# A change to a kernel

A Trainium2 kernel in raw Bass. Each change is traced through the code before it is run; then its result is given, and at the end why.

## The inputs

From the reference program:

~~~python
D_MODEL = 1024
BATCH = 1
SEQ = 256
DEPTH = 2
CHUNK = 64
D_CONV = 1024
CONV_GROUPS = 16
CONV_WIDTH = 3
D_SSM = 512
SSM_GROUP = 16
N_SSM_GROUPS = D_SSM // SSM_GROUP
SSM_STATE = 64
N_BRANCH = 2
PROJ_WIDTH = 3 * D_CONV + D_SSM + N_BRANCH * D_MODEL
D_FF = 7 * D_MODEL // 2
N_EXPERTS = 8
TOP_K = 2
N_DENSE = (DEPTH + 1) // 2
N_MOE = DEPTH // 2
RMS_EPS = 1e-6
DT_MIN = 1e-3
DT_MAX = 1e-1
kernel_name = "hybrid_conv_s5_moe_encoder"
_drawn_inputs = setup_inputs
def setup_inputs(seed: int = 0) -> dict:
    key = jax.random.key(seed)
    ks = jax.random.split(key, 32)
    f32 = jnp.float32
    nrm = lambda k, shape, scale: jax.random.normal(k, shape, f32) * scale
    n_idx = jnp.arange(SSM_STATE, dtype=f32)
    ssm_a_re = -0.5 + nrm(ks[5], (DEPTH, N_SSM_GROUPS, SSM_STATE), 0.01)
    ssm_a_im = math.pi * n_idx + nrm(ks[6], (DEPTH, N_SSM_GROUPS, SSM_STATE), 0.01)
    ssm_log_dt = jax.random.uniform(ks[7], (DEPTH, N_SSM_GROUPS), f32,
                                    math.log(DT_MIN), math.log(DT_MAX))
    return {
        "x": nrm(ks[0], (BATCH, SEQ, D_MODEL), 1.0),
        "norm_mix": 1.0 + nrm(ks[1], (DEPTH, D_MODEL), 0.02),
        "w_in": nrm(ks[2], (DEPTH, D_MODEL, PROJ_WIDTH), D_MODEL ** -0.5),
        "b_in": nrm(ks[3], (DEPTH, PROJ_WIDTH), 0.02),
        "conv_w": nrm(ks[4], (DEPTH, CONV_WIDTH, D_CONV), CONV_WIDTH ** -0.5),
        "w_conv_out": nrm(ks[8], (DEPTH, D_CONV, D_MODEL), D_CONV ** -0.5),
        "ssm_a_re": ssm_a_re,
        "ssm_a_im": ssm_a_im,
        "ssm_log_dt": ssm_log_dt,
        "ssm_b_re": nrm(ks[9], (DEPTH, N_SSM_GROUPS, SSM_STATE, SSM_GROUP), (2 * SSM_GROUP) ** -0.5),
        "ssm_b_im": nrm(ks[10], (DEPTH, N_SSM_GROUPS, SSM_STATE, SSM_GROUP), (2 * SSM_GROUP) ** -0.5),
        "ssm_c_re": nrm(ks[11], (DEPTH, N_SSM_GROUPS, SSM_GROUP, SSM_STATE), SSM_STATE ** -0.5),
        "ssm_c_im": nrm(ks[12], (DEPTH, N_SSM_GROUPS, SSM_GROUP, SSM_STATE), SSM_STATE ** -0.5),
        "ssm_d": nrm(ks[13], (DEPTH, D_SSM), 1.0),
        "w_glu": nrm(ks[14], (DEPTH, D_SSM, 2 * D_MODEL), D_SSM ** -0.5),
        "w_o": nrm(ks[15], (DEPTH, D_MODEL, D_MODEL), D_MODEL ** -0.5),
        "norm_ffn": 1.0 + nrm(ks[16], (DEPTH, D_MODEL), 0.02),
        "dense_w_gate": nrm(ks[17], (N_DENSE, D_MODEL, D_FF), D_MODEL ** -0.5),
        "dense_w_up": nrm(ks[18], (N_DENSE, D_MODEL, D_FF), D_MODEL ** -0.5),
        "dense_w_down": nrm(ks[19], (N_DENSE, D_FF, D_MODEL), D_FF ** -0.5),
        "router_w": nrm(ks[20], (N_MOE, D_MODEL, N_EXPERTS), D_MODEL ** -0.5),
        "router_b": nrm(ks[21], (N_MOE, N_EXPERTS), 0.01),
        "moe_w_gate": nrm(ks[22], (N_MOE, N_EXPERTS, D_MODEL, D_FF), D_MODEL ** -0.5),
        "moe_w_up": nrm(ks[23], (N_MOE, N_EXPERTS, D_MODEL, D_FF), D_MODEL ** -0.5),
        "moe_w_down": nrm(ks[24], (N_MOE, N_EXPERTS, D_FF, D_MODEL), D_FF ** -0.5),
        "norm_final": 1.0 + nrm(ks[25], (D_MODEL,), 0.02),
    }
def setup_inputs(seed=0):
    import zlib
    import numpy as np
    out = dict(_drawn_inputs(seed))
    spreads = {}
    factors = {'ssm_a_re': 8.0, 'router_b': 3.848, 'norm_final': 2.802}
    for name, (base, spread) in spreads.items():
        noise = np.random.default_rng([zlib.crc32(name.encode()), seed]).standard_normal(out[name].shape)
        drawn = base * np.exp(spread * noise) if base else spread * noise
        out[name] = __import__('jax').numpy.asarray(drawn.astype(out[name].dtype))
    for name, factor in factors.items():
        out[name] = (out[name] * factor).astype(out[name].dtype)
    return out
~~~

## The kernel

This version passes the check below. Parts that the changes do not touch are left out, as marked.

~~~python
import concourse.bass as bass
from concourse import mybir
from contextlib import ExitStack
def hybrid_encoder_kernel(
    nc, x, norm_mix, w_in, b_in, conv_w, w_conv_out, ssm_a_re, ssm_a_im, ssm_log_dt,
    ssm_b_re, ssm_b_im, ssm_c_re, ssm_c_im, ssm_d, w_glu, w_o, norm_ffn,
    dense_w_gate, dense_w_up, dense_w_down, router_w, router_b,
    moe_w_gate, moe_w_up, moe_w_down, norm_final, out,
):
    F32, F32R, I32, U32 = mybir.dt.float32, mybir.dt.float32r, mybir.dt.int32, mybir.dt.uint32
    ALU, ACT, AX = mybir.AluOpType, mybir.ActivationFunctionType, mybir.AxisListType
    P = 128
    T = x.shape[1]
    D = x.shape[2]
    L = w_in.shape[0]
    KC = D // P
    TH = T // P
    F = dense_w_gate.shape[2]
    E = moe_w_gate.shape[1]
    NS = ssm_a_re.shape[2]
    G = ssm_a_re.shape[1]
    CG = ssm_b_re.shape[3]
    DS = G * CG
    NST = G * NS // P
    NU = DS // P
# ... lines 26 to 30 left out
    PV_ROWS = 120
    PV_DT = PV_ROWS
    PV_N = PV_ROWS + NST
# ... lines 34 to 36 left out
    INDEX = [KINDS[:s].count(k) for s, k in enumerate(KINDS)]
    AT = {(k, i): s for s, (k, i) in enumerate(zip(KINDS, INDEX))}
# ... lines 39 to 44 left out
    RAW, SPL = 6, 3
    BC_AT = [3, 2]
    BU_AT = [3 + 2 * q for q in range(8)]
    Y_AT = [7 + 2 * q for q in range(8)]
# ... lines 49 to 55 stand in the diff
    with ctx:
        def sb(name, shape, dt=F32):
            return ctx.enter_context(nc.sbuf_tensor(name, shape, dt))
        def sem(name):
# ... lines 60 to 63 left out
        FR = sb("fr", [P, 4 * 2048], F32R)
# ... lines 65 to 69 left out
        def v3(ap, a):
            return ap.rearrange("p (a n) -> p a n", a=a)
        hH, hL = v3(FR[:, 0:2048], KC), v3(FR[:, 2048:4096], KC)
        pH, pL = v3(FR[:, 4096:6144], KC), v3(FR[:, 6144:8192], KC)
        yH, yL = v3(FR[:, 0:1024], NU), v3(FR[:, 2048:3072], NU)
        fH, fL = v3(FR[:, 4096:5120], 4), v3(FR[:, 6144:7168], 4)
        xgH, xgL = v3(FR[:, 0:1024], KC), v3(FR[:, 1024:2048], KC)
        tH, tL = v3(FR[:, 2048:2560], 4), v3(FR[:, 2560:3072], 4)
        zeroR = FR[:, 3072:3200]
        xT = v3(take(2048), KC)
# ... lines 80 to 85 left out
        tmpD = take(512)
        tmpP = take(512)
        ytmp = take(768)
        BTr, BTi, CTr, CTi = (v3(take(512), NU) for _ in range(4))
        cT = v3(regC, KC)
        hf = cT
# ... lines 92 to 98 left out
        braw = [v3(regS[:, 256 * i:256 * i + 256], NST) for i in range(2)]
        craw = [v3(regS[:, 512 + 256 * i:768 + 256 * i], NU) for i in range(2)]
# ... lines 101 to 111 left out
        ident = sb("ident", [P, P])
        tri = sb("tri", [P, P])
        onesM = sb("ones", [P, P])
        iota = sb("iota", [P, P])
        par = sb("par", [P, 2])
        pid = sb("pid", [P, 1], I32)
        KL = L * NST
# ... lines 119 to 123 left out
        rw = sb("rw", [P, KC, E])
        nst = sb("nst", [P, 16])
        moe = sb("moe", [P, 64 + 16 * 8])
        rkI = v3(sb("rki", [P, 2 * 12])[:, :], 2)
        gI = v3(sb("gi", [P, 2 * 12])[:, :], 2)
        meta = sb("meta", [P, 4], I32)
        gcur = sb("gcur", [P, 2])
        gslot = sb("gslot", [P, 1])
        zb = sb("zb", [P, 12])
        ps = ctx.enter_context(nc.psum_tensor("ps", [P, 8, 512], F32))
        raw_full = [sem(f"raw_full{i}") for i in range(RAW)]
        hi_ready, lo_ready, unit_used = sem("hi_ready"), sem("lo_ready"), sem("unit_used")
        x_in, par_in, bc_in, out_done = sem("x_in"), sem("par_in"), sem("bc_in"), sem("out_done")
        late_in, zero_ready = sem("late_in"), sem("zero_ready")
        phase_ready, sq_sum, v_half = sem("phase_ready"), sem("sq_sum"), sem("v_half")
        consts = sem("consts")
        pool_chain, dve_chain, act_chain = sem("pool_chain"), sem("dve_chain"), sem("act_chain")
        ldt_ready = sem("ldt_ready")
        xt_ps, pv_ps, pv_ready, x_copied = sem("xt_ps"), sem("pv_ps"), sem("pv_ready"), sem("x_copied")
        bprep, cprep, bt_ps, ct_ps, bct_ready = (
            sem(n) for n in ("bprep", "cprep", "bt_ps", "ct_ps", "bct_ready"))
        sq_ready, stat_ps, diag_ready, bc_ps, hf_ready, hh_ready, hl_ready = (
            sem(n) for n in ("sq_ready", "stat_ps", "diag_ready", "bc_ps", "hf_ready", "hh_ready", "hl_ready"))
# ... lines 147 to 155 left out
        r_logit, r_diff, r_tanh, r_sel, r_rank, r_meta, ht_ps, ht_ready, xa_ps, acc_init = (
            sem(n) for n in ("r_logit", "r_diff", "r_tanh", "r_sel", "r_rank", "r_meta", "ht_ps",
                             "ht_ready", "xa_ps", "acc_init"))
        e_sel, e_pt_ps, e_pt, e_xg_ps, e_xgh, e_xgl = (
            sem(n) for n in ("e_sel", "e_pt_ps", "e_pt", "e_xg_ps", "e_xgh", "e_xgl"))
# ... lines 161 to 172 left out
        def split_hi(act, n0, rounds=None):
            slot, n = n0 % RAW, half_unit(n0, rounds)
            fills = 16 * (n0 // RAW + 1)
            act.wait_ge(raw_full[slot], fills if rounds is None else rounds * 16 + fills)
            if n0 >= SPL:
                act.wait_ge(unit_used, n - (SPL - 1))
            act.activation(whi[:, slot % SPL, :], raw[:, slot, :], ACT.Copy).then_inc(hi_ready, 1)
# ... lines 180 to 190 left out
        vst = v3(regU[:, 0:256], 2)
        def parameter_rows(eng, l):
            rows = [(PV_B, b_in[l], 44), (PV_NM, norm_mix[l], KC), (PV_NF, norm_ffn[l], KC), (PV_D, ssm_d[l], NU)]
            eng.dma_start(ytmp[0:NST, 2 * l:2 * l + 2], ssm_log_dt[l].rearrange("(r g) -> r g", g=2)).then_inc(par_in, 16)
# ... lines 195 to 197 left out
            for r0, src, k in rows:
                eng.dma_start(vst[r0:r0 + k, l, :], src.rearrange("(r p) -> r p", p=P)).then_inc(par_in, 16)
# ... lines 200 to 203 left out
        def _(sp):
# ... lines 205 to 255 left out
            sp.wait_ge(r_meta, 1)
# ... lines 257 to 261 left out
            for j in range(2):
                slot = (MOE0 + j) % RAW
                sp.wait_ge(lo_ready, n_over * ITEM + (MOE0 + E * ITEM + j - (RAW - 1)))
# ... lines 265 to 268 left out
            sp.wait_ge(out_done, 16 * TH)
        @block.gpsimd
        def _(pool):
            n_chain = [0]
            def link(ins):
                n_chain[0] += 1
                ins.then_inc(pool_chain, 1)
                pool.wait_ge(pool_chain, n_chain[0])
            def mark(ins):
                n_chain[0] += 1
                ins.then_inc(pool_chain, 1)
            pool.dma_start(xin, x[0].rearrange("(h p) d -> p h d", p=P)).then_inc(x_in, 16)
            link(pool.memset(ident[:, :], 0.0))
            pool.affine_select(out=ident[:, :], in_=ident[:, :], compare_op=ALU.not_equal, fill=1.0,
                               base=0, pattern=[[-1, P]], channel_multiplier=1).then_inc(consts, 1)
            pool.memset(onesM[:, :], 1.0).then_inc(consts, 1)
            link(pool.memset(tri[:, :], 1.0))
            pool.affine_select(out=tri[:, :], in_=tri[:, :], compare_op=ALU.is_gt, fill=0.0,
                               base=0, pattern=[[1, P]], channel_multiplier=-1).then_inc(consts, 1)
            pool.iota(iota[:, :], pattern=[[1, P]], base=0, channel_multiplier=0,
                      allow_small_or_imprecise_dtypes=True).then_inc(consts, 1)
            pool.iota(pid[:, :], pattern=[[0, 1]], base=0, channel_multiplier=1).then_inc(consts, 1)
# ... lines 291 to 303 left out
            def double(l, k, m0, m1):
                w = 1 << k
                m = min(m1 - m0, 256 // w)
                for t0 in range(m0, m1, m):
                    ts = slice(t0, t0 + m)
                    er = pwr[:, k, l * NST + t0:l * NST + t0 + m].unsqueeze(2).to_broadcast([P, m, w])
                    ei = pwi[:, k, l * NST + t0:l * NST + t0 + m].unsqueeze(2).to_broadcast([P, m, w])
# ... lines 311 to 314 left out
                    mark(pool.tensor_tensor(s1, c0, ei, ALU.mult))
                    mark(pool.tensor_tensor(ta, s0, ei, ALU.mult))
                    link(pool.tensor_tensor(tb, s0, er, ALU.mult))
# ... lines 318 to 333 stand in the diff
                    pool.wait_ge(rot_done, 8 * l)
                link(pool.memset(cosT[:, :, 0:1], 1.0))
                link(pool.memset(sinT[:, :, 0:1], 0.0))
                NH = NST // 2
                for k in range(7):
                    if k > 0:
                        power(l, k)
                    if k < 4:
                        double(l, k, 0, NST)
# ... lines 343 to 345 left out
                pool.nop().then_inc(tab_ready, 1)
                rest = [[(4, NH, NST)], [(5, NH, NST)], [(6, NH, NH + 4)], [(6, NH + 4, NST)]]
                double(l, *rest[0][0])
                if l:
                    for (piece,) in rest[1:]:
                        double(l, *piece)
                    pool.nop().then_inc(tab_ready, 1)
                    norm_sums(2 * l)
                for q in range(8):
# ... lines 355 to 373 left out
                    if l == 0 and q < 3:
                        double(l, *rest[q + 1][0])
                        if q == 2:
                            pool.nop().then_inc(tab_ready, 1)
                if l + 1 < L:
                    pool.wait_ge(y_ps, 8 * (l + 1))
                    for i, (w, c) in enumerate(((ssm_b_re, ssm_c_re), (ssm_b_im, ssm_c_im))):
                        pool.dma_start(braw[i], w[l + 1].rearrange("(m g) n c -> (g n) m c", g=2)).then_inc(late_in, 16)
                        pool.dma_start(craw[i], c[l + 1].rearrange("(j g) c n -> (g c) j n", j=NU)).then_inc(late_in, 16)
                if l + 1 == L:
                    pool.wait_ge(y_ps, 8 * L)
                    pool.dma_start(gfin, norm_final.rearrange("(a n) -> a n", a=1).to_broadcast([P, D])).then_inc(late_in, 16)
# ... lines 386 to 393 left out
                norm_sums(2 * l + 1)
            pool.wait_ge(yl_ready, L)
            pool.memset(zeroR.bitcast(F32), 0.0).then_inc(zero_ready, 1)
        @block.scalar
        def _(act):
            n_chain = [0]
            def link(ins):
                n_chain[0] += 1
# ... lines 402 to 412 stand in the diff
                        act.wait_ge(x_copied, i + 1)
                    elif v == 2:
                        act.wait_ge(f_out, i + 1)
                    else:
                        wait_for(act, psum_free(v // 2, AT["w", i]))
                    act.activation(cT[:, 2 * i:2 * i + 2, :], xT[:, 2 * i:2 * i + 2, :], ACT.Square).then_inc(sq_ready, 1)
            def norm_hi(v):
                for i in range(4):
                    act.wait_ge(hf_ready, 4 * v + i + 1)
                    act.activation(hH[:, 2 * i:2 * i + 2, :], hf[:, 2 * i:2 * i + 2, :], ACT.Copy).then_inc(hh_ready, 1)
            def mixer(l):
                base = BASE[l]
                g0 = l * 10
                def early(s):
# ... lines 427 to 430 left out
                    if kind == "G":
# ... lines 432 to 434 left out
                        ins = act.activation(zg, ps[:, b0:b0 + 2, :].rearrange("p a n -> p (a n)"), ACT.Tanh, scale=0.5)
                        ins.then_inc(free_act, 1)
                        wait_for(act, psum_free(l, s))
                        act.activation(zg, zg, ACT.Copy, scale=0.5, bias=0.5).then_inc(gate_ready, 1)
# ... lines 439 to 456 left out
                    if kind in ("gc", "gs"):
                        wait_for(act, psum_free(l, s))
                        dst = (cT if kind == "gc" else gsT)[:, 2 * i:2 * i + 2, :]
                        act.activation(dst, dst, ACT.Copy, scale=0.5, bias=0.5).then_inc(gate_ready, 1)
                def late(s):
                    kind, i = KINDS[s], INDEX[s]
                    if kind == "b":
                        wait_for(act, psum_free(l, s))
                        act.activation(pH[:, 2 * i:2 * i + 2, :], gsT[:, 2 * i:2 * i + 2, :], ACT.Copy).then_inc(ph_ready, 1)
                    if kind == "V":
                        for j in range(2):
                            act.wait_ge(m_ready, 4 * l + 2 * i + j + 1)
                            t = 4 * i + 2 * j
                            act.activation(pH[:, t:t + 2, :], gsT[:, t:t + 2, :], ACT.Copy).then_inc(mh_ready, 1)
                for s in range(NSTEP + 1):
# ... lines 472 to 475 left out
                    if s < NSTEP:
                        split_hi(act, base + s + 2)
                    if s > 0 and s != AT["w", 0]:
                        late(s - 1)
                    if s in GELU_AT:
                        gi = GELU_AT.index(s)
                        act.wait_ge(gin_ready, 2 * l + gi + 1)
                        link(act.activation(ytmp[:, 0:512], ytmp[:, 0:512], ACT.Tanh, scale=0.7978845608028654))
                        act.activation(ytmp[:, 0:512], ytmp[:, 0:512], ACT.Copy, scale=0.5, bias=0.5).then_inc(gact_ready, 1)
                    if s == YSPLIT_AT:
                        act.wait_ge(gelu_done, 2 * (l + 1))
                        act.wait_ge(unit_used, base + AT["gs", 3] + 1)
                        act.activation(yH, uT, ACT.Copy).then_inc(yh_ready, 1)
# ... lines 489 to 497 stand in the diff
            norm_hi(1)
            n0 = NSTEP
            def f_tanh_step(blk, i, n):
                act.wait_ge(unit_used, n + 1)
                act.activation(tgF[:, i, :], ps[:, i, :], ACT.Tanh, scale=0.5).then_inc(f_tanh, 1)
            def f_hi_step(blk, i):
                act.wait_ge(f_hid, blk * 2 + (i + 1))
                act.activation(fH[:, 2 * i:2 * i + 2, :].rearrange("p a n -> p (a n)"), hbF[:, i, :], ACT.Copy).then_inc(f_hi, 1)
            def ffn_slot(blk, r, j):
# ... lines 507 to 509 left out
                split_hi(act, n0 + 4 + j + 2, r)
# ... lines 511 to 514 left out
            for j, (name, i) in enumerate(HEAD_STEPS):
                if j in (1, 2):
                    f_tanh_step(0, j - 1, n0 + j - 1)
                split_hi(act, n0 + j + 2)
# ... lines 519 to 523 left out
            for j in range(2):
                split_hi(act, n0 + ITEM + j)
                if j == 0:
                    f_hi_step(NB - 1, 1)
            norm_squares(2)
            norm_hi(2)
            mixer(1)
            norm_squares(3)
# ... lines 532 to 545 stand in the diff
                m = item * ITEM + MOE0
                def tanh_step(q, n):
                    act.wait_ge(unit_used, n)
                    act.activation(tgM, ps[:, 0, :], ACT.Tanh, scale=0.5).then_inc(e_tanh, 1)
                def thi_step(q):
                    act.wait_ge(e_t_ps, q + 1)
                    act.activation(FR[:, 2048:2560], ps[:, 2, :], ACT.Copy).then_inc(e_thi, 1)
                for j in range(4):
                    if j == 1:
                        act.wait_ge(e_pt_ps, item + 1)
                        act.activation(PT, ps[:, 7, 0:256], ACT.Copy).then_inc(e_pt, 1)
                        act.activation(gslot[:, :], ps[:, 7, 256:257], ACT.Copy).then_inc(e_pt, 1)
                    if j == 2:
                        tanh_step(item * NB, m + 2)
                    split_hi(act, MOE0 + j + 2, item * NB)
                with act.Fori(0, NB - 1) as r:
                    mm = m + r * 6
                    for j in range(6):
# ... lines 564 to 567 left out
                        split_hi(act, MOE0 + j + 6, item * NB + r)
                thi_step(item * NB + (NB - 1))
                act.wait_ge(e_xg_ps, item + 2)
                act.activation(FR[:, 0:1024], ps[:, 5:7, :].rearrange("p a n -> p (a n)"), ACT.Copy).then_inc(e_xgh, 1)
# ... lines 572 to 575 left out
                act.activation(ysc, ps[:, 3:5, :].rearrange("p a n -> p (a n)"), ACT.Copy,
                               scale=gslot[:, 0:1]).then_inc(e_y, 1)
            act.wait_ge(e_acc, n_over * 4 + 4 * E)
# ... lines 579 to 581 left out
        def _(dve):
            n_chain = [0]
            def link(ins):
                n_chain[0] += 1
                ins.then_inc(dve_chain, 1)
                dve.wait_ge(dve_chain, n_chain[0])
            def mark(ins):
                n_chain[0] += 1
                ins.then_inc(dve_chain, 1)
                return n_chain[0]
            def tt(o, a, b, op):
                return dve.tensor_tensor(o, a, b, op)
            def stt(o, a, s, b, op0, op1):
                return dve.scalar_tensor_tensor(out=o, in0=a, scalar=s, in1=b, op0=op0, op1=op1)
            def ts(o, a, s1, op0, s2=None, op1=None):
                if op1 is None:
                    return dve.tensor_scalar(o, a, s1, None, op0)
                return dve.tensor_scalar(o, a, s1, s2, op0, op1)
            MUL, ADD, SUB = ALU.mult, ALU.add, ALU.subtract
# ... lines 601 to 608 left out
            dve.wait_ge(consts, 5)
            dve.wait_ge(par_in, 16 * 8 * L)
            ldx = ytmp[0:NST, 64:64 + L * P].rearrange("p (l g n) -> p (l g) n", l=L, g=2)
            dve.tensor_copy(ldx, ytmp[0:NST, 0:2 * L].unsqueeze(2).to_broadcast([NST, 2 * L, P // 2])).then_inc(ldt_ready, 1)
            dve.wait_ge(pv_ps, 1)
# ... lines 614 to 623 left out
            sn, cs = p2[:, 0:KL], p2[:, KL:w2]
# ... lines 625 to 702 left out
            def prepare_bc(l):
# ... lines 704 to 706 left out
                if l == 0:
                    dve.wait_ge(bc_in, 16 * 6)
# ... lines 709 to 720 left out
                dve.nop().then_inc(bprep, 1)
# ... lines 722 to 728 left out
                dve.nop().then_inc(cprep, 1)
# ... lines 730 to 737 left out
            def norm(v):
                if v == 2:
                    for i in range(4):
                        dve.wait_ge(unit_used, BASE[1])
                        dve.tensor_copy(xT[:, 2 * i:2 * i + 2, :].rearrange("p a n -> p (a n)"), ps[:, 4 + i, :]).then_inc(f_out, 1)
# ... lines 743 to 748 left out
                dve.nop().then_inc(diag_ready, 1)
                dve.wait_ge(bc_ps, v + 1)
                pg = PV_NM if v % 2 == 0 else PV_NF
                def scaled(i):
                    for c in (2 * i, 2 * i + 1):
                        ins = stt(hf[:, c, :], xT[:, c, :], pv[:, v // 2, pg + c:pg + c + 1], ps[:, STAT_BANK[v], 256:512], MUL, MUL)
                    ins.then_inc(hf_ready, 1)
# ... lines 756 to 766 left out
            def rotate(l, q):
# ... lines 768 to 789 left out
                last = 0
                for a in range(2):
                    for z in (zr, zi):
                        o = z[:, buf, T * a:T * a + H]
                        last = mark(dve.tensor_tensor_scan(o, mg[a], o, 0.0, MUL, ADD))
                dve.wait_ge(dve_chain, last)
# ... lines 796 to 810 left out
            def gelu_in(l, gi):
# ... lines 812 to 817 left out
                dve.nop().then_inc(yd_done, 1)
# ... lines 819 to 823 left out
            def gelu_out(l, gi):
                y2 = uT[:, 2 * gi:2 * gi + 2, :].rearrange("p a n -> p (a n)")
                dve.wait_ge(gact_ready, 2 * l + gi + 1)
                tt(y2, y2, ytmp[:, 0:512], MUL).then_inc(gelu_done, 1)
            def mixer(l):
                base = BASE[l]
                def early(s):
                    kind, i = KINDS[s], INDEX[s]
                    b = bank_of(s)
                    if kind == "v":
# ... lines 834 to 844 left out
                        for w in range(3):
# ... lines 846 to 853 left out
                            dve.wait_ge(dve_chain, k)
# ... lines 855 to 883 left out
                    elif kind == "w":
                        dve.wait_ge(unit_used, base + s + 1)
                        xx = xT[:, 2 * i:2 * i + 2, :].rearrange("p a n -> p (a n)")
# ... lines 887 to 899 left out
                for s in range(NSTEP + 1):
                    if s > 0:
                        early(s - 1)
                    if s == BC_AT[l]:
                        finish_bc(l)
                    if s in GELU_AT:
                        gelu_in(l, GELU_AT.index(s))
                    if s == AT["w", 0]:
# ... lines 908 to 914 stand in the diff
                    if s > 0 and s != AT["w", 0]:
                        late(s - 1)
                    if s in BU_AT:
# ... lines 918 to 934 left out
            def f_silu_step(blk, i):
                dve.wait_ge(f_tanh, blk * 2 + (i + 1))
                stt(sgF[:, i, :], tgF[:, i, :], 1.0, ps[:, i, :], ADD, MUL).then_inc(f_silu, 1)
            def f_hid_step(blk, i, n):
                dve.wait_ge(unit_used, n + 1)
                dve.wait_ge(f_silu, blk * 2 + (i + 1))
                stt(hbF[:, i, :], sgF[:, i, :], 0.5, ps[:, 2 + i, :], MUL, MUL).then_inc(f_hid, 1)
# ... lines 942 to 976 left out
            mixer(1)
            norm(3)
            lg = v3(moe[:, 16:32], 2)
# ... lines 980 to 1032 stand in the diff
                dve.tensor_copy(gcur[:, :].unsqueeze(2), gI[:, :, item]).then_inc(e_sel, 1)
            def xg_lo(count):
                dve.wait_ge(e_xgh, count)
# ... lines 1036 to 1041 stand in the diff
                m = item * ITEM + MOE0
                def silu_step(q):
                    dve.wait_ge(e_tanh, q + 1)
                    stt(sgM, tgM, 1.0, ps[:, 0, :], ADD, MUL).then_inc(e_silu, 1)
                def hid_step(q, n):
                    dve.wait_ge(unit_used, n)
                    dve.wait_ge(e_silu, q + 1)
                    stt(hhM, sgM, 0.5, ps[:, 1, :], MUL, MUL).then_inc(e_hid, 1)
                def tlo_step(q):
                    dve.wait_ge(e_thi, q + 1)
                    tt(FR[:, 2560:3072], ps[:, 2, :], FR[:, 2048:2560].bitcast(F32), SUB).then_inc(e_tlo, 1)
# ... lines 1053 to 1074 left out
                dve.wait_ge(acc_init, 4)
                for k, bank in enumerate(COMB_BANKS):
# ... lines 1077 to 1079 left out
                    tt(a, a, ps[:, bank, :], ADD).then_inc(e_acc, 1)
            dve.wait_ge(fin_sq, TH)
            link(ts(nst[:, 8:10], nst[:, 0:2], 1.0 / D, MUL, RMS_EPS, ADD))
            inv_sqrt(nst[:, 2:4], nst[:, 8:10], nst[:, 4:6], nst[:, 6:8])
            dve.wait_ge(late_in, 16 * 5)
            for h in range(TH):
                stt(fin[:, h, :], acc[:, h, :], nst[:, 2 + h:3 + h], gfin, MUL, MUL).then_inc(fin_ready, 1)
# ... lines 1087 to 1098 stand in the diff
                    for h in range(TH):
# ... lines 1100 to 1105 stand in the diff
                return pe.matmul(o, w_l, x_h, start=False, stop=last, skip_group_check=True)
            def by_chunks(ready, bank, wh, wl, xh, xl):
                for k in range(KC):
                    if k % 2 == 0:
                        pe.wait_ge(ready[0], ready[1] + k // 2 + 1)
                    for j in range(2):
                        cols = slice(P * j, P * j + P)
                        ins = three(ps[:, bank, T * j:T * j + T], wh[:, k, cols], wl[:, k, cols], xh[:, k, :], xl[:, k, :],
# ... lines 1114 to 1124 stand in the diff
                ins.then_inc(stat_ps, 1)
                pe.wait_ge(diag_ready, v + 1)
                for h in range(TH):
                    ins = pe.matmul(ps[:, STAT_BANK[v], T + h * P:T + h * P + P], onesM[:, :], tmpD[:, h * P:h * P + P],
                                    start=True, stop=True)
                ins.then_inc(bc_ps, 1)
            def prepare_bc(l):
# ... lines 1132 to 1134 left out
                for i in range(2):
                    for j in range(NU):
                        ins = pe.transpose(ps[:, 4 + i, P * j:P * j + P], bd[i][:, P * j:P * j + P], ident[:, :])
                ins.then_inc(bt_ps, 1)
                pe.wait_ge(cprep, l + 1)
                pe.wait_ge(hf_ready, 8 * l + 4)
                for i in range(2):
                    for j in range(NU):
                        ins = pe.transpose(ps[:, 6 + i, P * j:P * j + P], cx[i][:, P * j:P * j + P], ident[:, :])
# ... lines 1144 to 1205 left out
            def up_or_gate(n, slot, bank, first_use=False):
                wh, wl = v3(whi[:, slot % SPL, :], 8), v3(wlo[:, slot % SPL, :], 8)
                pe.wait_ge(lo_ready, n + 1)
                if first_use:
                    by_chunks((hl_ready, 4), bank, wh, wl, hH, hL).then_inc(unit_used, 1)
# ... lines 1211 to 1227 left out
            for j, (name, i) in enumerate(HEAD_STEPS):
                n = n0 + j
                up_or_gate(n, n % RAW, j, first_use=(j == 0))
            pe.wait_ge(hf_ready, 8)
            for i in range(4):
                pe.matmul(ps[:, 4 + i, :], ident[:, :], xT[:, 2 * i:2 * i + 2, :], start=True, stop=False, skip_group_check=True)
            with pe.Fori(0, NB - 1) as r:
                for j, (name, i) in enumerate(LOOP_STEPS):
# ... lines 1236 to 1240 left out
                    elif name == "u":
# ... lines 1242 to 1244 left out
                        down(n, slot, r, i)
            for i in range(2):
                down(n0 + ITEM - 2 + i, (n0 + ITEM - 2 + i) % RAW, NB - 1, i, last=(i == 1))
            norm(2)
# ... lines 1249 to 1260 stand in the diff
                for c in range(KC):
                    ins = pe.transpose(ps[:, 2 * h + c // 4, P * (c % 4):P * (c % 4) + P], hf[:, c, h * P:h * P + P], ident[:, :])
                    if c % 4 == 3:
                        ins.then_inc(ht_ps, 1)
            pe.wait_ge(r_sel, 1)
            sel = v3(moe[:, 96:112], 2)
            pe.matmul(ps[:, 7, 32:40], tri[:, :], sel[:, 0, :], start=True, stop=True)
            pe.matmul(ps[:, 7, 40:48], onesM[:, :], sel[:, 0, :], start=True, stop=False)
# ... lines 1269 to 1281 stand in the diff
                for c in range(KC):
                    for h in range(TH):
# ... lines 1284 to 1292 stand in the diff
                wh, wl = v3(whi[:, slot % SPL, :], 4), v3(wlo[:, slot % SPL, :], 4)
                pe.wait_ge(lo_ready, n + 1)
                for k in range(4):
                    o, c = ps[:, bank, :], 4 * i + k
                    pe.matmul(o, xgH[:, c, :], wh[:, k, :], start=(c == 0), stop=False, skip_group_check=True)
                    pe.matmul(o, xgH[:, c, :], wl[:, k, :], start=False, stop=False, skip_group_check=True)
                    ins = pe.matmul(o, xgL[:, c, :], wh[:, k, :], start=False, stop=(c == KC - 1), skip_group_check=True)
                ins.then_inc(unit_used, 1)
            def expert_down(n, slot, q, i, last=False):
# ... lines 1302 to 1304 left out
                for k in range(2):
                    for j in range(2):
                        o, c, cols = ps[:, 3 + j, :], 2 * i + k, slice(512 * j, 512 * j + 512)
                        pe.matmul(o, tH[:, c, :], wh[:, k, cols], start=False, stop=False, skip_group_check=True)
                        pe.matmul(o, tH[:, c, :], wl[:, k, cols], start=False, stop=False, skip_group_check=True)
                        ins = pe.matmul(o, tL[:, c, :], wh[:, k, cols], start=False, stop=last and c == 3, skip_group_check=True)
                ins.then_inc(unit_used, 1)
            def turn_hidden(q):
                pe.wait_ge(e_hid, q + 1)
                for c in range(4):
                    ins = pe.transpose(ps[:, 2, P * c:P * c + P], hhM[:, P * c:P * c + P], ident[:, :])
                ins.then_inc(e_t_ps, 1)
            with pe.Fori(0, n_over + E) as item:
                m = item * ITEM + MOE0
                q0 = item * NB
                pe.wait_ge(e_xgl, item + 1)
                for j, (name, i) in enumerate(HEAD_STEPS):
                    if j == 0:
# ... lines 1323 to 1328 stand in the diff
                        for h in range(TH):
                            pe.transpose(ps[:, 7, P * h:P * h + P], PM[:, h, :], ident[:, :])
                        pe.matmul(ps[:, 7, 256:257], PM[:, 0, :], gcur[:, 0:1], start=True, stop=False)
# ... lines 1332 to 1334 left out
                for j in range(2):
                    pe.matmul(ps[:, 3 + j, :], zeroR, xgH[:, 0:4, :], start=True, stop=False, skip_group_check=True)
                with pe.Fori(0, NB - 1) as r:
                    mm = m + r * 6
                    q = q0 + r
                    for j, (name, i) in enumerate(LOOP_STEPS):
# ... lines 1341 to 1384 left out
~~~

## The check

Each version is built for the chip and then run in the instruction-level simulator with its race detector on. The run must end, and the outputs must be finite and agree with the reference within bounds. A version can fail by a data race, a semaphore race, a deadlock, NaN or inf, wrong values, a read of memory that it has not written, or a refusal by the build. The simulator fills memory that was never written with NaN and refuses most reads of bytes that still belong to an earlier tile.

## Change 1, to the kernel above

~~~diff
--- before.py
+++ after.py
@@ -49,7 +49,9 @@
     GELU_AT = [14, 22]
     YSPLIT_AT = 24
     PAIR = [(q, q + 4) if q < 4 else (q + 4, q + 8) for q in range(8)]
+    XA_BANK = [4, 3, 2, 1]
     STAT_BANK = [7, 7, 3, 7]
+    SUMMED = [4, 6, 4, 6]
     def bank_of(s):
         return (s % 2) * 2 + (s // 2) % 2
     ctx = ExitStack()
@@ -318,16 +320,16 @@
                     mark(pool.tensor_tensor(c1, c1, ta, ALU.subtract))
                     link(pool.tensor_tensor(s1, s1, tb, ALU.add))
             def norm_sums(v):
-                for i in (1, 2):
+                for i in range(1, SUMMED[v] // 2):
                     pool.wait_ge(sq_ready, 4 * v + i + 1)
                     ins = pool.tensor_tensor(cT[:, 0:2, :], cT[:, 0:2, :], cT[:, 2 * i:2 * i + 2, :], ALU.add)
-                    if i == 1:
+                    if i < SUMMED[v] // 2 - 1:
                         link(ins)
                 ins.then_inc(sq_sum, 1)
+            norm_sums(0)
             for n in range(2):
                 pool.wait_ge(hi_ready, n + 1)
                 pool.tensor_tensor(wlo[:, n, :], raw[:, n, :], whi[:, n, :].bitcast(F32), ALU.subtract).then_inc(lo_ready, 1)
-            norm_sums(0)
             pool.wait_ge(phase_ready, 1)
             for l in range(L):
                 if l:
@@ -402,11 +404,8 @@
                 ins.then_inc(act_chain, 1)
                 act.wait_ge(act_chain, n_chain[0])
             parameter_rows(act, 0)
-            for i, (w, c) in enumerate(((ssm_b_re, ssm_c_re), (ssm_b_im, ssm_c_im))):
-                act.dma_start(braw[i], w[0].rearrange("(m g) n c -> (g n) m c", g=2)).then_inc(bc_in, 16)
-                act.dma_start(craw[i], c[0].rearrange("(j g) c n -> (g c) j n", j=NU)).then_inc(bc_in, 16)
-            act.dma_start(rw[:, :, :], router_w[0].rearrange("(k p) e -> p k e", p=P)).then_inc(bc_in, 16)
-            act.dma_start(moe[:, 0:E], router_b[0:1, :].to_broadcast([P, E])).then_inc(bc_in, 16)
+            act.wait_ge(consts, 5)
+            link(act.activation(gslot[:, :], ident[:, 0:1], ACT.Copy))
             def norm_squares(v):
                 for i in range(4):
                     if v == 0:
@@ -489,9 +488,14 @@
             for i in range(4):
                 act.wait_ge(xt_ps, i + 1)
                 act.activation(xT[:, 2 * i:2 * i + 2, :].rearrange("p a n -> p (a n)"), ps[:, i, :], ACT.Copy).then_inc(x_copied, 1)
-                if i < 2:
-                    split_hi(act, i)
             norm_squares(0)
+            split_hi(act, 0)
+            split_hi(act, 1)
+            for i, (w, c) in enumerate(((ssm_b_re, ssm_c_re), (ssm_b_im, ssm_c_im))):
+                act.dma_start(braw[i], w[0].rearrange("(m g) n c -> (g n) m c", g=2)).then_inc(bc_in, 16)
+                act.dma_start(craw[i], c[0].rearrange("(j g) c n -> (g c) j n", j=NU)).then_inc(bc_in, 16)
+            act.dma_start(rw[:, :, :], router_w[0].rearrange("(k p) e -> p k e", p=P)).then_inc(bc_in, 16)
+            act.dma_start(moe[:, 0:E], router_b[0:1, :].to_broadcast([P, E])).then_inc(bc_in, 16)
             norm_hi(0)
             mixer(0)
             norm_squares(1)
@@ -532,14 +536,15 @@
             for b in range(4):
                 act.wait_ge(ht_ps, b + 1)
                 act.activation(htok[:, b // 2, 512 * (b % 2):512 * (b % 2) + 512], ps[:, b, :], ACT.Copy).then_inc(ht_ready, 1)
-            act.wait_ge(r_diff, 1)
-            act.activation(moe[:, 8:10], moe[:, 10:12], ACT.Tanh, scale=0.5).then_inc(r_tanh, 1)
+                if b == 1:
+                    act.wait_ge(r_diff, 1)
+                    act.activation(moe[:, 8:10], moe[:, 10:12], ACT.Tanh, scale=0.5).then_inc(r_tanh, 1)
+            act.wait_ge(e_xg_ps, 1)
+            act.activation(FR[:, 0:1024], ps[:, 5:7, :].rearrange("p a n -> p (a n)"), ACT.Copy).then_inc(e_xgh, 1)
             for b in range(4):
                 act.wait_ge(xa_ps, b + 1)
-                bank = (4, 5, 0, 1)[b]
+                bank = XA_BANK[b]
                 act.activation(acc[:, b // 2, 512 * (b % 2):512 * (b % 2) + 512], ps[:, bank, :], ACT.Copy).then_inc(acc_init, 1)
-            act.wait_ge(e_xg_ps, 1)
-            act.activation(FR[:, 0:1024], ps[:, 5:7, :].rearrange("p a n -> p (a n)"), ACT.Copy).then_inc(e_xgh, 1)
             act.wait_ge(r_meta, 1)
             n_over = act.value_load(meta[0:1, 0:1], min_val=0, max_val=3)
             with act.Fori(0, n_over + E) as item:
@@ -908,7 +913,7 @@
                         late(s - 1)
                     if s < NSTEP:
                         split_lo(dve, base + s + 2)
-                    if s == BC_AT[l] - 2:
+                    if s == 0:
                         if l == 0:
                             prepare_bc(0)
                         link(dve.memset(ucv[:, :, 0:2], 0.0))
@@ -980,53 +985,38 @@
             mx = v3(moe[:, 32:48], 2)
             ix = v3(moe[:, 48:64], 2)
             oh0, oh1 = v3(moe[:, 64:80], 2), v3(moe[:, 80:96], 2)
-            sel, gt = v3(moe[:, 96:112], 2), v3(moe[:, 112:128], 2)
+            sel = v3(moe[:, 96:112], 2)
+            gt = gI[:, :, 0:E]
             rk = v3(moe[:, 128:144], 2)
-            t16, t16b = v3(moe[:, 144:160], 2), v3(moe[:, 160:176], 2)
+            t16 = v3(moe[:, 144:160], 2)
             over, cs = moe[:, 176:184], moe[:, 184:192]
+            mark(dve.memset(rkI[:, :, E:12], -1.0))
+            mark(dve.memset(gI[:, :, E:12], 0.0))
             dve.wait_ge(r_logit, 1)
-            for h in range(2):
-                link(tt(lg[:, h, :], ps[:, 7, 8 * h:8 * h + 8], moe[:, 0:E], ADD))
-                link(dve.max(mx[:, h, :], lg[:, h, :]))
-                link(dve.max_index(ix[:, h, :].bitcast(U32), mx[:, h, :], lg[:, h, :]))
+            link(tt(lg, v3(ps[:, 7, 0:16], 2), moe[:, 0:E].unsqueeze(1).to_broadcast([P, 2, E]), ADD))
+            mark(dve.max(mx[:, 0, :], lg[:, 0, :]))
+            link(dve.max(mx[:, 1, :], lg[:, 1, :]))
             tt(moe[:, 10:12], mx[:, :, 0], mx[:, :, 1], SUB).then_inc(r_diff, 1)
+            mark(dve.max_index(ix[:, 0, :].bitcast(U32), mx[:, 0, :], lg[:, 0, :]))
+            link(dve.max_index(ix[:, 1, :].bitcast(U32), mx[:, 1, :], lg[:, 1, :]))
             link(dve.tensor_copy(t16, ix.bitcast(U32)))
             for h in range(2):
-                link(ts(oh0[:, h, :], iota[:, 0:E], t16[:, h, 0:1], ALU.is_equal))
-                link(ts(oh1[:, h, :], iota[:, 0:E], t16[:, h, 1:2], ALU.is_equal))
+                mark(ts(oh0[:, h, :], iota[:, 0:E], t16[:, h, 0:1], ALU.is_equal))
+                ins = ts(oh1[:, h, :], iota[:, 0:E], t16[:, h, 1:2], ALU.is_equal)
+                last = mark(ins)
+            dve.wait_ge(dve_chain, last)
             tt(sel, oh0, oh1, ADD).then_inc(r_sel, 1)
             dve.wait_ge(r_tanh, 1)
-            link(ts(moe[:, 12:14], moe[:, 8:10], 0.5, MUL, 0.5, ADD))
+            mark(ts(moe[:, 12:14], moe[:, 8:10], 0.5, MUL, 0.5, ADD))
             link(ts(moe[:, 14:16], moe[:, 8:10], -0.5, MUL, 0.5, ADD))
-            for h in range(2):
-                link(ts(gt[:, h, :], oh0[:, h, :], moe[:, 12 + h:13 + h], MUL))
-                link(stt(gt[:, h, :], oh1[:, h, :], moe[:, 14 + h:15 + h], gt[:, h, :], MUL, ADD))
+            mark(ts(gt[:, 0, :], oh0[:, 0, :], moe[:, 12:13], MUL))
+            link(ts(gt[:, 1, :], oh0[:, 1, :], moe[:, 13:14], MUL))
+            mark(stt(gt[:, 0, :], oh1[:, 0, :], moe[:, 14:15], gt[:, 0, :], MUL, ADD))
+            link(stt(gt[:, 1, :], oh1[:, 1, :], moe[:, 15:16], gt[:, 1, :], MUL, ADD))
             dve.wait_ge(r_rank, 1)
             dve.wait_ge(r_sel, 1)
             link(stt(rk, v3(ps[:, 7, 32:48], 2), 1.0, sel, ADD, MUL))
-            link(ts(rk, rk, -1.0, ADD))
-            link(dve.tensor_copy(rkI[:, :, 0:E], rk))
-            link(dve.tensor_copy(gI[:, :, 0:E], gt))
-            link(dve.memset(rkI[:, :, E:12], -1.0))
-            link(dve.memset(gI[:, :, E:12], 0.0))
-            link(ts(over, ps[:, 7, 64:72], float(P), ALU.is_gt))
-            link(dve.tensor_tensor_scan(cs, onesM[:, 0:E], over, 0.0, MUL, ADD))
-            link(dve.tensor_copy(meta[:, 0:1], cs[:, E - 1:E]))
-            link(ts(rk, rk, -float(P - 1), ADD))
-            for j in range(3):
-                mj = moe[:, 144:152]
-                link(ts(mj, cs, float(j + 1), ALU.is_equal))
-                link(tt(mj, mj, over, MUL))
-                link(tt(moe[:, 152:160], mj, iota[:, 0:E], MUL))
-                link(dve.reduce_sum(moe[:, 160:161], moe[:, 152:160], axis=AX.X))
-                link(dve.tensor_copy(meta[:, 1 + j:2 + j], moe[:, 160:161]))
-                for h in range(2):
-                    link(tt(moe[:, 152:160], mj, rk[:, h, :], MUL))
-                    link(dve.reduce_sum(moe[:, 160:161], moe[:, 152:160], axis=AX.X))
-                    link(ts(rkI[:, h, E + j:E + j + 1], moe[:, 160:161], -1.0, ADD))
-                    link(tt(moe[:, 152:160], mj, gt[:, h, :], MUL))
-                    link(dve.reduce_sum(gI[:, h, E + j:E + j + 1], moe[:, 152:160], axis=AX.X))
-            dve.nop().then_inc(r_meta, 1)
+            link(ts(rkI[:, :, 0:E], rk, -1.0, ADD))
             def select_tokens(item):
                 for h in range(2):
                     dve.tensor_scalar(PM[:, h, :], iota[:, :], rkI[:, h, item], None, ALU.is_equal).then_inc(e_sel, 1)
@@ -1036,6 +1026,26 @@
                 tt(FR[:, 1024:2048], ps[:, 5:7, :].rearrange("p a n -> p (a n)"), FR[:, 0:1024].bitcast(F32),
                    SUB).then_inc(e_xgl, 1)
             select_tokens(slice(0, 1))
+            mj, ids = v3(tmpD[:, 0:24], 3), v3(tmpD[:, 24:48], 3)
+            prod, idf = tmpD[:, 48:96].rearrange("p (h j e) -> p h j e", h=2, j=3), tmpD[:, 96:99]
+            mj4 = mj.unsqueeze(1).to_broadcast([P, 2, 3, E])
+            mark(ts(rk, rk, -float(P), ADD))
+            link(ts(over, ps[:, 7, 64:72], float(P), ALU.is_gt))
+            link(dve.tensor_tensor_scan(cs, onesM[:, 0:E], over, 0.0, MUL, ADD))
+            mark(dve.tensor_copy(meta[:, 0:1], cs[:, E - 1:E]))
+            for j in range(3):
+                last = mark(ts(mj[:, j, :], cs, float(j + 1), ALU.is_equal))
+            dve.wait_ge(dve_chain, last)
+            link(tt(mj, mj, over.unsqueeze(1).to_broadcast([P, 3, E]), MUL))
+            mark(tt(ids, mj, iota[:, 0:E].unsqueeze(1).to_broadcast([P, 3, E]), MUL))
+            link(tt(prod, mj4, rk.unsqueeze(2).to_broadcast([P, 2, 3, E]), MUL))
+            mark(dve.reduce_sum(idf, ids, axis=AX.X))
+            link(dve.reduce_sum(rkI[:, :, E:E + 3], prod, axis=AX.X))
+            mark(dve.tensor_copy(meta[:, 1:4], idf))
+            mark(ts(rkI[:, :, E:E + 3], rkI[:, :, E:E + 3], -1.0, ADD))
+            link(tt(prod, mj4, gt.unsqueeze(2).to_broadcast([P, 2, 3, E]), MUL))
+            link(dve.reduce_sum(gI[:, :, E:E + 3], prod, axis=AX.X))
+            dve.nop().then_inc(r_meta, 1)
             xg_lo(1)
             n_over = dve.value_load(meta[0:1, 0:1], min_val=0, max_val=3)
             with dve.Fori(0, n_over + E) as item:
@@ -1087,12 +1097,6 @@
         @block.tensor
         def _(pe):
             pe.wait_ge(consts, 5)
-            pe.wait_ge(ldt_ready, 1)
-            for l in range(L):
-                pe.transpose(ps[:, 6, l * PV_N:l * PV_N + PV_ROWS], vst[0:PV_ROWS, l, :], ident[0:PV_ROWS, 0:PV_ROWS])
-                ins = pe.transpose(ps[:, 6, l * PV_N + PV_DT:l * PV_N + PV_N], ytmp[0:NST, 64 + l * P:64 + l * P + P],
-                                   ident[0:NST, 0:NST])
-            ins.then_inc(pv_ps, 1)
             pe.wait_ge(x_in, 16)
             for i in range(4):
                 for c in (2 * i, 2 * i + 1):
@@ -1100,6 +1104,12 @@
                         o = (c % 2) * T + h * P
                         ins = pe.transpose(ps[:, i, o:o + P], xin[:, h, c * P:c * P + P], ident[:, :])
                 ins.then_inc(xt_ps, 1)
+            pe.wait_ge(ldt_ready, 1)
+            for l in range(L):
+                pe.transpose(ps[:, 6, l * PV_N:l * PV_N + PV_ROWS], vst[0:PV_ROWS, l, :], ident[0:PV_ROWS, 0:PV_ROWS])
+                ins = pe.transpose(ps[:, 6, l * PV_N + PV_DT:l * PV_N + PV_N], ytmp[0:NST, 64 + l * P:64 + l * P + P],
+                                   ident[0:NST, 0:NST])
+            ins.then_inc(pv_ps, 1)
             def three(o, w_h, w_l, x_h, x_l, first, last):
                 pe.matmul(o, w_h, x_h, start=first, stop=False, skip_group_check=True)
                 pe.matmul(o, w_h, x_l, start=False, stop=False, skip_group_check=True)
@@ -1114,11 +1124,11 @@
                                     k == 0 and j == 0, k == KC - 1)
                 return ins
             def norm(v):
-                for c in (0, 1, KC - 2, KC - 1):
+                for c in [0, 1] + list(range(SUMMED[v], KC)):
                     if c == 0:
                         pe.wait_ge(sq_sum, v + 1)
-                    if c == KC - 2:
-                        pe.wait_ge(sq_ready, 4 * v + 4)
+                    elif c % 2 == 0:
+                        pe.wait_ge(sq_ready, 4 * v + c // 2 + 1)
                     for h in range(TH):
                         ins = pe.matmul(ps[:, STAT_BANK[v], h:h + 1], cT[:, c, h * P:h * P + P], onesM[:, 0:1],
                                         start=(c == 0 and h == 0), stop=(c == KC - 1), skip_group_check=True)
@@ -1249,12 +1259,13 @@
             pe.wait_ge(f_out, 4)
             mixer(1)
             norm(3)
-            pe.wait_ge(hf_ready, 16)
             pe.wait_ge(bc_in, 16 * 6)
-            for h in range(TH):
-                for c in range(KC):
+            for c in range(KC):
+                if c % 2 == 0:
+                    pe.wait_ge(hf_ready, 12 + c // 2 + 1)
+                for h in range(TH):
                     ins = pe.matmul(ps[:, 7, E * h:E * h + E], hf[:, c, h * P:h * P + P], rw[:, c, :],
-                                    start=(c == 0), stop=(c == KC - 1))
+                                    start=(c == 0 and h == 0), stop=(c == KC - 1), skip_group_check=True)
             ins.then_inc(r_logit, 1)
             wait_for(pe, psum_free(1, NSTEP - 1))
             for h in range(TH):
@@ -1269,13 +1280,10 @@
             pe.matmul(ps[:, 7, 40:48], tri[:, :], sel[:, 1, :], start=False, stop=True)
             pe.matmul(ps[:, 7, 64:72], onesM[:, :], sel[:, 0, :], start=True, stop=False)
             pe.matmul(ps[:, 7, 64:72], onesM[:, :], sel[:, 1, :], start=False, stop=True).then_inc(r_rank, 1)
-            for b in range(4):
+            def turn_residual(b):
                 h = b // 2
-                bank = (4, 5, 0, 1)[b]
-                if b == 2:
-                    pe.wait_ge(ht_ready, 2)
                 for c in range(4 * (b % 2), 4 * (b % 2) + 4):
-                    ins = pe.transpose(ps[:, bank, P * (c % 4):P * (c % 4) + P], xT[:, c, h * P:h * P + P], ident[:, :])
+                    ins = pe.transpose(ps[:, XA_BANK[b], P * (c % 4):P * (c % 4) + P], xT[:, c, h * P:h * P + P], ident[:, :])
                 ins.then_inc(xa_ps, 1)
             def gather(count):
                 pe.wait_ge(e_sel, count * 3)
@@ -1284,9 +1292,11 @@
                         ins = pe.matmul(ps[:, 5 + c // 4, P * (c % 4):P * (c % 4) + P], htok[:, h, c * P:c * P + P],
                                         PM[:, h, :], start=(h == 0), stop=(h == TH - 1))
                 ins.then_inc(e_xg_ps, 1)
+            turn_residual(0)
             pe.wait_ge(ht_ready, 4)
-            pe.wait_ge(acc_init, 4)
             gather(1)
+            for b in range(1, 4):
+                turn_residual(b)
             pe.wait_ge(r_meta, 1)
             n_over = pe.value_load(meta[0:1, 0:1], min_val=0, max_val=3)
             def expert_product(n, slot, bank, i):
@@ -1323,6 +1333,7 @@
                         pe.wait_ge(e_silu, q0)
                     if j == 2:
                         pe.wait_ge(e_hid, q0)
+                        pe.wait_ge(acc_init, 4)
                     expert_product(m + j, (MOE0 + j) % RAW, 0 if name == "g" else 1, i)
                     if j == 0:
                         pe.wait_ge(e_acc, item * 4)
~~~

### Trace

**Step 1. Hunks in order.**
- Names: `XA_BANK = [4, 3, 2, 1]` and `SUMMED = [4, 6, 4, 6]`.
- Pool: `norm_sums` takes its range from `SUMMED`, and `norm_sums(0)` moves before the two `wlo` splits (cT, sq_ready, sq_sum).
- ACT start: four `braw`/`craw` DMAs plus `rw` and `moe` leave. A `consts` wait and a copy into `gslot` come in.
- ACT prologue: `norm_squares(0)` precedes `split_hi` 0 and 1, then the bc DMAs follow.
- ACT MoE: the tanh sits after `b == 1`, and the xg copy (banks 5, 6) precedes the residual copies.
- DVE mixer: `prepare_bc(0)` and the `ucv` memset run at s == 0.
- DVE router: fused operations, `gt` lives in `gI`, and overflow work follows `select_tokens` with scratch in `tmpD`.
- PE start: x transposes precede the parameter transposes.
- PE norm: the chunk list follows `SUMMED`.
- PE router: logits run chunk-outer in bank 7, gated by `hf_ready` per chunk pair.
- PE residual: `turn_residual`, with `gather(1)` after residual 0. `acc_init` 4 is awaited at j == 2 of an item.

**Step 2. Norm sums.** v=0: `range(1, 2)` gives i=1 only. It waits for `sq_ready` 2, does not link, and increments `sq_sum`. PE sums c = 0, 1, 4, 5, 6, 7, waiting for `sq_ready` 3 at c=4 and 4 at c=6. Chunks 2 and 3 are folded into 0 and 1, so each chunk counts once. v=1: i=1 links and i=2 increments; PE takes 0, 1, 6, 7 with `sq_ready` 8 at c=6. v=2 is like v=0 and v=3 like v=1, ending at 16. All eight squares are counted in each norm.

**Step 3. Can the new start order hang?** ACT waits for `consts` 5, and Pool gives exactly five increments with no wait on ACT. ACT then needs `xt_ps` 1 to 4; PE needs `consts` and `x_in` for those, both from Pool. Pool needs `sq_ready` 2, then `hi_ready` 1 and 2, which ACT gives later in that same order. DVE at s=0 waits for `bc_in` 96, and ACT issues those six DMAs before `norm_hi(0)`. No cycle forms in the printed lines.

**Step 4. Start buffers.** `gslot` is written from `ident[:, 0:1]`, which `consts` 5 covers; the copy is linked, and later writes come from ACT too. The parameter transposes read `vst` and `ytmp` and now follow the x transposes. Banks are 6 and 0 to 3, disjoint. DVE still waits for `pv_ps`. The first mixer matmul into banks 0 to 3 follows `norm(0)`, whose `sq_ready` 4 implies all four `x_copied`. Definitions of `bd`, `cx` and `ucv` are left out, so aliasing from the one-step move cannot be read off.

**Step 5. Router values.** `lg` is [P, 2, 8] from bank 7 columns 0:16 plus a broadcast bias. `max` for h=0 is marked and for h=1 linked before `mx` is read. `max_index` likewise precedes `t16`. `oh0` and `oh1` are awaited through `last` before `sel`. Gates: `moe` 12 and 13 scale `oh0`; 14 and 15 scale `oh1`; each pair ends in a link.
Old overflow rank was (rk − 1) − 127 = rk − 128; now it is rk − P = rk − 128. The `rkI` columns get the sum minus 1 as before. `mj` is [P, 3, 8]. `prod` has 2·3·8 = 48 elements in columns 48:96, and `idf` is 96:99. A partition plus three free dimensions fits the three 3-D patterns that the Trainium skill's DVE scalar-operand page gives for tensor_tensor. `moe` ends at 192, as `cs` does.

**Step 6. `tmpD` scratch.** Its last printed reader is PE in `norm(3)`, through `tmpD[:, h * P:h * P + P]` before `bc_ps`, which DVE awaited. Whether PM shares these bytes is in omitted lines; nothing printed decides it.

**Step 7. MoE waits.** ACT makes `ht_ready` 2, then waits for `r_diff`, which DVE gives straight after the maxima. PE awaits `r_sel`, which does not need tanh. DVE gets `r_tanh`, then `r_rank`, then gives `e_sel` 3. PE's `gather(1)` needs `ht_ready` 4 and `e_sel` 3. ACT then gets `e_xg_ps` 1 and goes on to `xa_ps` 1 to 4. No cycle forms.

**Step 8. Residual banks.** Residual 0 goes to bank 4; 1, 2 and 3 go to banks 3, 2 and 1 after `ht_ready` 4, when ACT has emptied banks 0 to 3. Gather writes 5 and 6 while nobody reads them. The first expert products write bank 0 for the gate; bank 1 comes at j=2, where `acc_init` 4 is awaited. Banks 3 and 4 are zero-started afterwards. DVE's late read of bank 7 columns 64:72 precedes `r_meta`, and PE next writes bank 7 inside the item loop after `r_meta` 1. These are ordered.

**Step 9. Does the logit accumulation survive one start?** The order is (c0,h0), (c0,h1), (c1,h0) and so on. (c0,h0) has start set and clears the bits of bank 7; (c0,h1) finds its bits clear and overwrites columns 8:16; the rest add. The sums come out right in themselves.

**Step 10. What else uses bank 7 at that time?** The old line was `pe.wait_ge(hf_ready, 16)`, removed here. The new wait is `pe.wait_ge(hf_ready, 12 + c // 2 + 1)`: 13 for c=0, 14 for c=2, 16 only for c=6. On DVE, `scaled(i)` makes `hf[:, c, :]` from `ps[:, STAT_BANK[v], 256:512]`, and `STAT_BANK[3]` is 7. `hf_ready` 13 comes when `scaled(0)` is done; `scaled(1)`, `scaled(2)` and `scaled(3)` still have to read bank 7.

Trip by trip: at 13, PE writes `ps[:, 7, 0:8]` and `[8:16]` for c=0, 1 while DVE reads bank 7 columns 256:512 for chunks 2 and 3. At 14, PE writes for c=2, 3 beside DVE's reads for chunks 4 and 5. At 15 the same holds with chunks 6 and 7. Only from 16 are the reads over. `bc_in` was satisfied long ago, so it does not delay PE.

**Step 11. Do disjoint columns help?** The Trainium skill's PSUM page says a TensorE write and a VectorE read in one bank and quadrant collide even at different columns, and that software must guard by bank and quadrant. Both accesses cover all 128 partitions, so every quadrant is shared. No other wait lies between `bc_ps` and the logits on PE; `psum_free(1, NSTEP - 1)` comes after them. The accesses are unordered and will in fact overlap.

**Step 12. Weighing.** The router's early start against DVE's remaining norm reads in bank 7 is the fault met first, before any new MoE work. Steps 4 and 6 leave hidden aliasing as a lesser doubt. Values would be right if only bytes were compared, so a pass needs a checker indifferent to banks. The forecast is a PSUM bank conflict between PE and DVE.

Verdict before the run: it fails with a data race (chance of passing: 20 in 100).

### Result

The version failed with a data race.

~~~text
PsumBankConflict: PSUM bank conflict (core 0): PE WRITE(ps) and the earlier DVE READ(ps) both use PSUM bank 7, partitions 0-31, and nothing orders them: the earlier instruction is DVE instruction #854 and engine PE is only synchronized with DVE instructions through #848.
Prior Instruction I-3335 : DVE TensorScalarPtr out=[dt.float32@fp_set+3840:[[18448, 128], [1, 256]]] in=[dt.float32@fp_set+1792:[[18448, 128], [1, 256]], dt.float32@pv_set+219:[[272, 128], [1, 1]], dt.float32@ps_set+3840:[[4096, 128], [1, 256]]] op0=AluOpType.mult reverse0=False op1=AluOpType.mult reverse1=False apply_transpose=False is_tensor_scalar_addr=False is_scalar_tensor_tensor=True is_tensor_tensor_scan=False negate_second_output=False  update:S[hf_ready]++1
Current Instruction I-7978 :  PE Matmult wait:S[hf_ready]>=13 out=[dt.float32@ps_set+3584:[[4096, 128], [1, 8]]] in=[dt.float32@rw_set:[[64, 128], [1, 8]], dt.float32@fp_set+2048:[[18448, 128], [1, 128]]] start_tensor_calc=True stop_tensor_calc=False tile_size=(128, 128) tile_position=(0, 0) 
~~~

## Trying a fix

Step 10 found this. The message's PE Matmult waits for `hf_ready` 13 and writes bank 7, columns 0:8; DVE #854 is chunk 7's read of columns 256:512. PE is synchronized only through #848, chunk 1. Moving the logits to bank 4 separates them and keeps the per-chunk waits.

~~~diff
--- before.py
+++ after.py
@@ -994,5 +994,5 @@
             mark(dve.memset(gI[:, :, E:12], 0.0))
             dve.wait_ge(r_logit, 1)
-            link(tt(lg, v3(ps[:, 7, 0:16], 2), moe[:, 0:E].unsqueeze(1).to_broadcast([P, 2, E]), ADD))
+            link(tt(lg, v3(ps[:, 4, 0:16], 2), moe[:, 0:E].unsqueeze(1).to_broadcast([P, 2, E]), ADD))
             mark(dve.max(mx[:, 0, :], lg[:, 0, :]))
             link(dve.max(mx[:, 1, :], lg[:, 1, :]))
@@ -1265,5 +1265,5 @@
                     pe.wait_ge(hf_ready, 12 + c // 2 + 1)
                 for h in range(TH):
-                    ins = pe.matmul(ps[:, 7, E * h:E * h + E], hf[:, c, h * P:h * P + P], rw[:, c, :],
+                    ins = pe.matmul(ps[:, 4, E * h:E * h + E], hf[:, c, h * P:h * P + P], rw[:, c, :],
                                     start=(c == 0 and h == 0), stop=(c == KC - 1), skip_group_check=True)
             ins.then_inc(r_logit, 1)
~~~

Logits and norm reads now use different banks. DVE's logit read precedes `r_sel`, which PE awaits before residual 0 reuses bank 4 and before the rank products write bank 7. Earlier mixer use of bank 4 is likely finished, since PE has passed `diag_ready` and `sq_ready` 16, but those lines are left out. A hidden alias of `tmpD` with PM, or of the early `prepare_bc` buffers, remains the main risk. Chance of passing: 77 in 100.

The patched version passed the check.

The run confirms that the logits in bank 4 are free of the conflict in the check; the patched version was not run on a chip. The patch cures the fault and adds no wait, so the start per chunk pair stays. It gives up none of the change. The forecast's word on earlier mixer use of bank 4 rests on left-out lines, and the race detector reported nothing there. Waiting for `hf_ready` 16 would also order the pair but lose that start.

## Why change 1 failed

The deciding rule goes by bank and quadrant, not by address: the message states it, and the Trainium skill's PSUM page says the same. Before the change, `pe.wait_ge(hf_ready, 16)` covered all four `scaled` calls, so the same bank was safe.

On a chip. That page measured a TensorE write against a VectorE read at disjoint columns as an error with mostly wrong read data, so the run would be expected to end with that error if the two overlapped (not run).

The trace in hindsight. The forecast was right. Step 10 decided it, by setting wait 13 against the reads of bank 7 still to come; step 11 supplied the bank rule.

Step 11 claims more than is shown in "will in fact overlap", and so does step 10 where it sets PE's writes beside DVE's reads in time: the code shows only that nothing orders the pair, and the message says the same. Overlap in time was not shown.

Steps 4 and 6 left aliasing open, for `bd`, `cx`, `ucv` and PM, on left-out lines. The patched version keeps those edits and passed, so the simulator settles them for its check, as it does the wait cycles examined in steps 3 and 7. The trace named no second fault, and the run showed none.

To carry over. When one wait for a whole norm is split into per-chunk waits so that PE can start early, check whether PE then writes a bank and quadrant that another engine still reads or writes for later chunks, even at other columns.
